# A change to a kernel

A Trainium2 kernel in raw Bass. Each change is traced through the code before it is run; then its result is given, and at the end why.

## The inputs

From the reference program:

~~~python
D_MODEL = 1024
BATCH = 1
SEQ = 512
DEPTH = 2
CHUNK = 64
RMS_EPS = 1e-6
S5_WIDTH = 512
S5_GROUP_CH = 16
S5_GROUPS = S5_WIDTH // S5_GROUP_CH
S5_STATE = 64
ML_HEADS = 4
ML_HEAD_DIM = 128
ML_WIDTH = ML_HEADS * ML_HEAD_DIM
ML_CONV = 4
AB_IN = S5_WIDTH + 3 * ML_WIDTH
AB_OUT = S5_WIDTH + ML_WIDTH
SWA_Q_HEADS = 16
SWA_KV_HEADS = 2
SWA_GROUP = SWA_Q_HEADS // SWA_KV_HEADS
SWA_HEAD_DIM = 64
SWA_WINDOW = 128
SWA_WIN_CHUNKS = SWA_WINDOW // CHUNK
SWA_QKV = (SWA_Q_HEADS + 2 * SWA_KV_HEADS) * SWA_HEAD_DIM
N_REL_BUCKETS = 32
REL_MAX_DIST = 128
D_FF = 2816
FFN_CONV = 3
N_EVEN = (DEPTH + 1) // 2
N_ODD = DEPTH // 2
kernel_name = 'hybrid_s5_mlstm_swa_convffn'
~~~

The reference program's inputs, by name, type and shape:

~~~text
x: float32 [1, 512, 1024]
rel_bias: float32 [32, 16]
norm_mix_g: float32 [2, 1024]
norm_ffn_g: float32 [2, 1024]
norm_final_g: float32 [1024]
ffn_w_up: float32 [2, 1024, 5632]
ffn_conv_w: float32 [2, 3, 2816]
ffn_conv_b: float32 [2, 2816]
ffn_w_down: float32 [2, 2816, 1024]
ab_w_in: float32 [1, 1024, 2048]
s5_log_dt: float32 [1, 32]
s5_a_re: float32 [1, 32, 64]
s5_a_im: float32 [1, 32, 64]
s5_b_re: float32 [1, 32, 64, 16]
s5_b_im: float32 [1, 32, 64, 16]
s5_c_re: float32 [1, 32, 16, 64]
s5_c_im: float32 [1, 32, 16, 64]
s5_d: float32 [1, 512]
s5_w_glu: float32 [1, 512, 512]
ml_conv_w: float32 [1, 4, 512]
ml_conv_b: float32 [1, 512]
ml_w_q: float32 [1, 4, 128, 128]
ml_w_k: float32 [1, 4, 128, 128]
ml_w_gates: float32 [1, 1536, 8]
ml_b_gates: float32 [1, 8]
ml_norm_g: float32 [1, 512]
ab_w_out: float32 [1, 1024, 1024]
swa_w_qkv: float32 [1, 1024, 1280]
swa_b_qkv: float32 [1, 1280]
swa_sinks: float32 [1, 16]
swa_w_o: float32 [1, 1024, 1024]
~~~

## The kernel

This version passes the check below. Parts that the changes do not touch are left out, as marked.

~~~python
from contextlib import ExitStack
import numpy as np
import concourse.bass as bass
from concourse import mybir
P = 128
SEQ = 512
DM = 1024
KB = DM // P
D_FF = 2816
FJ = D_FF // P
HEADS = 4
SB = SEQ // P
GROUPS, GCH, STATE = 32, 16, 64
PAIRS = GROUPS // 2
CH = P // GCH
NCH = SEQ // CH
SUP = 8
HALF_CH = NCH // 2
QH, AHD, WIN = 16, 64, 64
NC = SEQ // WIN
KW = 2 * WIN + 1
EPS = 1e-6
DEN_SCALE = EPS * P / DM
NUM_BANK = (6, 0, 6, 0)
EXPM_LOG = 10
T_IN, T_QK = 0, 12
T_O = 13
T_GLU = 17
T_YB = 19
T_YA = 21
T_OUT = 23
T_UP = [27, 113]
T_DN = [T_UP[0] + 2 * FJ, T_UP[1] + 2 * FJ]
T_QKV = T_DN[0] + 3 * KB
NQKV = 10
T_WO = T_QKV + NQKV
T_END = T_DN[1] + 3 * KB
assert T_WO + KB == T_UP[1] and T_END % 2 == 1
O_IN, O_O, O_GLU, O_OUT = 0, 12, 16, 20
O_UP = [28, 98]
O_DN = [O_UP[0] + 2 * FJ, O_UP[1] + 2 * FJ]
O_QKV = O_DN[0] + KB
O_WO = O_QKV + NQKV
assert O_WO + KB == O_UP[1]
RAWS, RING = 2, 4
IN_BANK = (0, 1, 2, 3, 4, 5, 6, 0, 1, 2, 3, 0, 1, 2, 3, 0)
QK_BANK = (1, 2, 3, 0)
E_WIDTH = tuple(SEQ - P * s for s in range(SB))
E_AT = tuple(sum(E_WIDTH[:s]) for s in range(SB))
COLS = {}
def _col(name, n):
    COLS[name] = (sum(w for _, w in COLS.values()), n)
for _n, _w in (("g_mix0", KB), ("g_ffn0", KB), ("g_mix1", KB), ("g_ffn1", KB), ("g_fin", KB),
               ("fw0", 4 * FJ), ("fw1", 4 * FJ), ("mlw", 4 * HEADS), ("mlb", HEADS), ("mlg", HEADS),
               ("bqkv", NQKV), ("sink", QH // 2), ("bgate", 1), ("ddiag", GROUPS),
               ("ldt", PAIRS), ("are", PAIRS), ("aim", PAIRS), ("wg", 12 * 8), ("selg", 8)):
    _col(_n, _w)
NCOL = sum(w for _, w in COLS.values())
OUT_TILES = [T_YA, T_YA, T_YA + 1, T_YA + 1] + [T_OUT + k for k in range(4)]
OUT_SPLITS = [None, T_YA + RING, None, T_YA + 1 + RING] + [T_OUT + k + RING for k in range(4)]
WO_TILES = [T_WO + m for m in range(KB)]
WO_SPLITS = [T_WO + m + RING for m in range(KB)]
ITEMS = 2 * KB
WO_FIRST = {14: ((0, 0), (1, 0), (2, 0), (0, 1), (1, 1)), 15: ((2, 1), (3, 0), (3, 1), (0, 2), (1, 2)),
            16: ((2, 2), (3, 2), (0, 3), (1, 3), (2, 3)), 17: ((3, 3), (0, 4), (1, 4), (2, 4), (3, 4)),
            18: ((0, 5), (1, 5), (2, 5), (3, 5))}
def used_count(t):
    return t + 1 if t < T_QK else t if t < T_GLU else t - 2
class Steps:
    def __init__(self, sem):
        self.sem, self.n, self.i, self.per = sem, 0, None, 0
    def up(self, ins):
        ins.then_inc(self.sem, 1)
        self.n += 1
    def value(self):
        return self.n if self.i is None else self.i * self.per + self.n
    def enter(self, i, per):
        self.i, self.per, self.base = i, per, self.n
    def leave(self, iters):
        assert self.n - self.base == self.per, (self.n - self.base, self.per)
        self.i, self.n = None, self.base + self.per * iters
def build(nc, wstream, xT, params, bc, consts, band, outT, u_scratch):
    f32, f32r = mybir.dt.float32, mybir.dt.float32r
    ACT, ALU, AX = mybir.ActivationFunctionType, mybir.AluOpType, mybir.AxisListType
    ctx = ExitStack()
    def sem(name):
        return ctx.enter_context(nc.semaphore(name))
    top = [nc.sbuf_base + (-nc.sbuf_base) % 64]
    def at(name, shape, offset, dt=f32):
        return nc.alloc_sbuf_tensor_at(name, shape, dt, offset=offset)
    def size(shape):
        return (int(np.prod(shape[1:])) * 4 + 63) // 64 * 64
    def sb(name, shape, dt=f32):
        o = top[0]
        top[0] += size(shape)
        return at(name, shape, o, dt)
# ... lines 97 to 111 left out
    prm = sb("prm", [P, NCOL + 1])
    def col(name, j=0, parts=P):
        o = COLS[name][0] + j
        return prm[0:parts, o:o + 1]
    def cols(name, parts=P):
        o, n = COLS[name]
        return prm[0:parts, o:o + n]
    base = top[0]
    end = nc.sbuf_usable_end
    def plan(*items, start=base):
        o, out = start, []
        for name, shape, dt in items:
            out.append(at(name, shape, o, dt))
            o += size(shape)
        assert o <= end, (items[0][0], o - end)
        return out
# ... lines 128 to 135 left out
    (ff, gg, qT, kT, uc, uperm, xchi, xclo, sigo, xs, ksb) = plan(
        ("ff", F4, f32), ("gg", F4, f32), ("qT", [P, HEADS, SEQ], f32), ("kT", [P, HEADS, SEQ], f32),
        ("uc", [P, GROUPS, NCH], f32), ("uperm", [P, 4, SEQ], f32),
        ("xchi", [P, 4, SEQ], f32r), ("xclo", [P, 4, SEQ], f32r), ("sigo", [P, 4, SEQ], f32),
        ("xs", [P, 2, PAIRS, NCH], f32), ("ksb", [P, GROUPS, GCH], f32))
    gg_at = base + size(F4)
    m1_at = base + 2 * size(F4)
    v_at = m1_at + 3 * 8192
    xc_at = v_at + 8192
    sigo_at = xc_at + 2 * 8192
    toep = at("toep", [P, CH, GROUPS, GCH], gg_at)
    gtmp = at("gtmp", [P, 2, PAIRS, GCH], base)
    gsig = at("gsig", [P, 4, SEQ], base)
# ... lines 149 to 167 left out
    tail = sigo_at + 8192 + size([P, 2, PAIRS, NCH]) + 2048
    bcp, xpad, cacc, xcf, ptmp, sm, qq, acol, turn = plan(
        ("bcp", [P, 4, PAIRS * GCH], f32), ("xpad", [P, 3 + SEQ], f32), ("cacc", [P, SEQ], f32),
        ("xcf", [P, SEQ], f32), ("ptmp", [P, 4, 256], f32), ("sm", [P, 40, PAIRS], f32),
        ("qq", [P, 2, SUP, 2 * PAIRS], f32), ("acol", [P, SB, HEADS], f32),
        ("turn", [P, 2, PAIRS, HALF_CH], f32), start=tail)
    pt_at = tail + 4096 + 2112 + 2 * 2048
    ebuf = at("ebuf", [P, sum(E_WIDTH)], tail + 4096)
    tprod = at("tprod", [P, 2, PAIRS, HALF_CH], gg_at)
    uprod = at("uprod", [P, 2, PAIRS, HALF_CH], gg_at + 4096)
    xr = at("xr", [P, 2, 2, PAIRS, HALF_CH], gg_at + 8192)
    kt = at("kt", [P, SEQ], tail + 4096)
    skipb = at("skipb", [GCH, SEQ], ssum_at - 2048)
    rtmp = at("rtmp", [P, 2, 2, PAIRS, GCH], tail + 4096 + 2112)
    fre, fim = ff[:, 0, :, :], ff[:, 1, :, :]
    gre, gim = gg[:, 0, :, :], gg[:, 1, :, :]
    (aq, akd, avT, vwin, bandsb, sbuf2, pbuf, ptb, ohi, olo, st) = plan(
        ("aq", [P, 8, SEQ], f32), ("akd", [P, 2, WIN + SEQ], f32), ("avT", [P, WIN + SEQ], f32),
        ("vwin", [P, NC, P], f32), ("bandsb", [P, 8, P], f32), ("sbuf2", [P, 2, 4, KW], f32),
        ("pbuf", [P, 4, 4, KW], f32), ("ptb", [P, 2, SEQ], f32), ("ohi", [P, 8, SEQ], f32r),
        ("olo", [P, 8, SEQ], f32r), ("st", [P, 4, 3, 4], f32))
    assert base + 5 * 16384 + 4096 <= h_at
    outb = at("outb", [P, KB, SEQ], xn_at)
    bank = [ctx.enter_context(nc.psum_tensor(f"bank{b}", [P, SEQ], f32)) for b in range(8)]
    raw_in = [sem(f"raw_in{s}") for s in range(RAWS)]
    half_in = [sem(f"half_in{t}") for t in range(RING)]
    gain_in, half_hi, half_lo = sem("gain_in"), sem("half_hi"), sem("half_lo")
    hi_done, lo_done = sem("hi_done"), sem("lo_done")
    tile_used = sem("tile_used")
    out_freed = sem("out_freed")
    params_in, con_in, bc_in, band_in = sem("params_in"), sem("con_in"), sem("bc_in"), sem("band_in")
    x_in = [sem(f"x_in{k}") for k in range(KB)]
    consts_set = sem("consts_set")
    pads_set = sem("pads_set")
    sq_done, acc_done = sem("sq_done"), sem("acc_done")
    mean_done, rstd_done, rms_done = sem("mean_done"), sem("rstd_done"), sem("rms_done")
    xhi_done, xlo_done = sem("xhi_done"), sem("xlo_done")
# ... lines 205 to 240 left out
    kdup_in = sem("kdup_in")
    qkv_done, vwin_ready, vwin_copied = sem("qkv_done"), sem("vwin_ready"), sem("vwin_copied")
    asc_ready, asc_read, asc_done, aexp_done, anorm_done, apt_ready, apt_copied, ao_ready = (sem(n) for n in (
        "asc_ready", "asc_read", "asc_done", "aexp_done", "anorm_done", "apt_ready", "apt_copied", "ao_ready"))
    asum_inv = sem("asum_inv")
    out_done, out_saved = sem("out_done"), sem("out_saved")
    half_ready, half_added, half_squared, half_mean, half_log, half_factor = (sem(n) for n in (
        "half_ready", "half_added", "half_squared", "half_mean", "half_log", "half_factor"))
    HALF = [slice(0, SEQ // 2), slice(SEQ // 2, SEQ)]
# ... lines 250 to 252 left out
    def wait_tile_used(eng, t):
        if isinstance(t, tuple):
            eng.wait_ge(tile_used, t[1] * t[2] + used_count(t[0]))
        elif t == T_QK:
            eng.wait_ge(qk_ready, 8)
        elif t in (T_GLU, T_GLU + 1):
            eng.wait_ge(glu_ready, 2 * (t - T_GLU + 1))
        else:
            eng.wait_ge(tile_used, used_count(t))
    @block.sync
    def _(sp):
# ... lines 264 to 283 left out
        def load(t, s, need):
            sp.wait_ge(lo_done, need)
            sp.dma_start(raw[:, s, :], wstream[t]).then_inc(raw_in[s], 16)
        def loads(t0, t1):
            with sp.Fori(t0 // 2, t1 // 2) as r:
                need0, need1 = sp.snap(r * 2 - 1), sp.snap(r * 2)
                sp.wait_ge(lo_done, need0)
                sp.dma_start(raw[:, 0, :], pairs_of[r, 0]).then_inc(raw_in[0], 16)
                sp.wait_ge(lo_done, need1)
                sp.dma_start(raw[:, 1, :], pairs_of[r, 1]).then_inc(raw_in[1], 16)
# ... lines 294 to 301 left out
        def gather(s):
            src = u_scratch.rearrange("m (g i) s c -> i (m g) s c", i=GCH)[:, :, CH - 1 - s, :]
            sp.dma_start(uc[s * GCH:(s + 1) * GCH, :, :], src).then_inc(u_back, 16)
# ... lines 305 to 324 left out
        sp.wait_ge(tile_used, used_count(T_DN[0] + 3 * KB - 1))
        sp.dma_start(bandsb[:, :, :], band).then_inc(band_in, 16)
        loads(T_QKV + 5, T_QKV + 7)
        sp.wait_ge(qkv_done, 1)
        sp.dma_start(akd[AHD:P, 0, WIN:], akd[0:AHD, 0, WIN:]).then_inc(kdup_in, 16)
        sp.dma_start(akd[0:AHD, 1, WIN:], akd[AHD:P, 1, WIN:]).then_inc(kdup_in, 16)
        loads(T_QKV + 7, T_END - 1)
        load(T_END - 1, 0, T_END - 2)
# ... lines 333 to 338 left out
    def _(pool):
        steps = Steps(pool_step)
        G = nc.gpsimd
        def do(ins):
            steps.up(ins)
        def settle():
            pool.wait_ge(pool_step, steps.value())
# ... lines 346 to 351 left out
        def sum_squares(first):
            for m in range(KB):
                add_square(KB * first + m, m)
        def add_square(n, m):
            pool.wait_ge(sq_done, n + 1)
            if m == 0:
                pool.wait_ge(mean_done, n // KB)
                G.tensor_copy(ssum[:, :], sq[:, m % 2, :]).then_inc(acc_done, 1)
            else:
                pool.wait_ge(acc_done, n)
                G.tensor_tensor(ssum[:, :], ssum[:, :], sq[:, m % 2, :], ALU.add).then_inc(acc_done, 1)
# ... lines 363 to 368 left out
        def tt(o, a, b, op):
            do(G.tensor_tensor(o, a, b, op))
        def ts(o, a, s1, op0, s2=None, op1=ALU.bypass):
            if s2 is None:
                do(G.tensor_scalar(o, a, s1, None, op0))
            else:
                do(G.tensor_scalar(o, a, s1, s2, op0, op1))
        def both(ap):
            return ap.unsqueeze(1).to_broadcast([P, 2] + list(ap.shape)[1:])
        def product(a, b0, b1, t=Tt, u=Uu):
            tt(t, a, both(b0), ALU.mult)
            tt(u, a, both(b1), ALU.mult)
            settle()
# ... lines 382 to 429 left out
        BB = bcp[:, 0:2, :].rearrange("p r (a b) -> p r a b", b=GCH)
        def wide(ap):
            return ap.unsqueeze(1).unsqueeze(3).to_broadcast([P, 2, PAIRS, GCH])
        def g_step(s, src, br, bi, last=None):
            tt(T5, src, wide(br), ALU.mult)
            tt(U5, src, wide(bi), ALU.mult)
            settle()
            tt(gg[:, 0, :, s * GCH:(s + 1) * GCH], T5[:, 0], U5[:, 1], ALU.subtract)
            ins = G.tensor_tensor(gg[:, 1, :, s * GCH:(s + 1) * GCH], T5[:, 1], U5[:, 0], ALU.add)
            steps.up(ins) if last is None else ins.then_inc(last, 1)
            if last is None:
                settle()
# ... lines 442 to 446 left out
        for n in (1, 2, 4):
# ... lines 448 to 453 left out
            ins = G.tensor_tensor(qq[:, 1, n:2 * n, :], Tq[:, 1, 0:n, :], Uq[:, 0, 0:n, :], ALU.add)
            ins.then_inc(q_done, 1) if n == 4 else steps.up(ins)
            if n < 4:
                settle()
# ... lines 458 to 489 left out
        CC = bcp[:, 2:4, :].rearrange("p r (a b) -> p r a b", b=GCH)
# ... lines 491 to 502 left out
        G.tensor_tensor(skipb[:, :].rearrange("p (g i) -> p g i", i=GCH),
                        ident[0:GCH, 0:GCH].unsqueeze(1).to_broadcast([GCH, GROUPS, GCH]),
                        cols("ddiag", GCH).unsqueeze(2).to_broadcast([GCH, GROUPS, GCH]),
                        ALU.mult).then_inc(skip_set, 1)
        def turned_by(dst, src, back):
            tt(tprod[:, :, :, :], src, turn[:, 0:1, :, :].to_broadcast([P, 2, PAIRS, HALF_CH]), ALU.mult)
            tt(uprod[:, :, :, :], src, turn[:, 1:2, :, :].to_broadcast([P, 2, PAIRS, HALF_CH]), ALU.mult)
            settle()
            tt(dst[:, 0], tprod[:, 0], uprod[:, 1], ALU.add if back else ALU.subtract)
            return G.tensor_tensor(dst[:, 1], tprod[:, 1], uprod[:, 0], ALU.subtract if back else ALU.add)
# ... lines 513 to 515 left out
        for b in range(2):
            turned_by(xr[:, b], part[b], True).then_inc(turned, 1)
            pool.wait_ge(turned, b + 1)
            settle()
# ... lines 520 to 550 left out
    def _(act):
        steps = Steps(act_step)
        A = nc.scalar.activation
        def split_hi(t, i=0, per=0):
            act.wait_ge(raw_in[t % RAWS], i * (8 * per) + 16 * (t // RAWS + 1))
            if t >= RING:
                wait_tile_used(act, (t - RING, i, per) if per else t - RING)
            A(whi[:, t % RING, :], raw[:, t % RAWS, :], ACT.Copy).then_inc(hi_done, 1)
        def square(src, n, slot, i=0, per=0):
            if n >= 2:
                act.wait_ge(acc_done, i * per + n - 1)
            A(sq[:, slot, :], src, ACT.Square).then_inc(sq_done, 1)
# ... lines 563 to 575 left out
        def row_factor(n):
            act.preload_act_table_set("natural_log_exp_and_others")
            act.wait_ge(mean_done, n + 1)
            if n:
                act.wait_ge(out_freed, (0, O_GLU, O_DN[0], O_WO)[n])
            A(rstd[:, :], bank[7][:, :], ACT.Ln, bias=prm[:, NCOL:NCOL + 1]).then_inc(rms_done, 1)
            act.wait_ge(rms_done, n + 1)
            A(rstd[:, :], rstd[:, :], ACT.Exp, scale=-0.5).then_inc(rstd_done, 1)
# ... lines 584 to 586 left out
        for k in range(KB):
            act.wait_ge(x_in[k], 16)
            A(xhi[:, k, :], xin[:, k, :], ACT.Copy, scale=col("g_mix0", k)).then_inc(xhi_done, 1)
            t, part = k // 2, slice(512 * (k % 2), 512 * (k % 2) + 512)
            act.wait_ge(raw_in[t % RAWS] if k % 2 else half_in[t], 16 * (t // RAWS + 1) if k % 2 else 16)
            A(whi[:, t, part], raw[:, t % RAWS, part], ACT.Copy).then_inc(hi_done if k % 2 else half_hi, 1)
            if k == 0:
                act.wait_ge(params_in, 16)
                A(sm[:, 39, :], cols("ldt"), ACT.Exp).then_inc(dt_done, 1)
        for m in range(KB):
            square(xin[:, m, :], m, m % 2)
# ... lines 598 to 626 left out
        for b in range(8):
            act.wait_ge(m1_ready, b + 1)
            dst = (m1re if b < 4 else m1im)[:, 4 * (b % 4):4 * (b % 4) + 4, :]
            A(dst, bank[4 + b % 4][:, :].rearrange("p (j q) -> p j q", q=P), ACT.Copy).then_inc(m1_copied, 1)
        act.wait_ge(k_ready, 1)
        A(kt[:, :], bank[3][:, :], ACT.Copy).then_inc(kt_copied, 1)
# ... lines 633 to 659 left out
        def decay(hd, s):
            act.wait_ge(nmb_ready, hd + 1)
            if hd:
                act.wait_ge(w_done, SB * (hd - 1) + s + 1)
            A(ebuf[:, E_AT[s]:E_AT[s] + E_WIDTH[s]], bank[2][:, P * s:], ACT.Exp, bias=acol[:, s, hd:hd + 1]).then_inc(e_done, 1)
        def head_squares(hd):
            act.wait_ge(w_used, SB * (hd + 1))
            if hd:
                act.wait_ge(hms_ready, hd)
            A(hsq[:, :], bank[NUM_BANK[hd]][:, :], ACT.Square).then_inc(hsq_done, 1)
            if hd >= 2:
                act.wait_ge(yb_done, hd - 1)
            A(dsq[:, hd % 2, :], bank[NUM_BANK[hd] + 1][:, :], ACT.Square, scale=DEN_SCALE ** 0.5).then_inc(dsq_done, 1)
        def head_factor(hd):
            act.wait_ge(hms_added, hd + 1)
            steps.up(A(dsq[:, hd % 2, :], dsq[:, hd % 2, :], ACT.Ln, scale=float(DM // P)))
            act.wait_ge(act_step, steps.value())
            A(dsq[:, hd % 2, :], dsq[:, hd % 2, :], ACT.Exp, scale=-0.5).then_inc(hfac_done, 1)
        def head_hi(hd):
            act.wait_ge(o_scaled, hd + 1)
            A(xhi[:, 4 + hd, :], hb[:, hd % 2, :], ACT.Copy).then_inc(ybhi_done, 1)
        def s5_output(q):
            act.wait_ge(y_ready, q + 1)
            A(ysb[:, q // 2, :, 4 * (q % 2):4 * (q % 2) + 4, :].rearrange("p t j i -> p j t i"),
              bank[6 + q % 2][:, :].rearrange("p (j t i) -> p j t i", t=CH, i=GCH), ACT.Copy).then_inc(y_copied, 1)
        def s5_gelu(half):
            for k in range(2):
                act.wait_ge(yt_ready, 2 * half + k + 1)
                A(ga[:, 2 * half:2 * half + 2, 256 * k:256 * k + 256].rearrange("p f (t c) -> p t f c", c=NCH),
                  bank[2 + k][:, :].rearrange("p (t f c) -> p t f c", f=2, c=NCH),
                  ACT.Gelu_apprx_tanh).then_inc(gelu_done, 1)
            act.wait_ge(gelu_done, 2 * half + 2)
            for m in (2 * half, 2 * half + 1):
                A(xhi[:, m, :], ga[:, m, :], ACT.Copy).then_inc(gahi_done, 1)
# ... lines 694 to 726 left out
        def gate(m):
            act.wait_ge(glu_ready, m + 1)
            A(gsig[:, m, :], bank[4 + m][:, :], ACT.Sigmoid).then_inc(glusig_done, 1)
        def gated_hi(m):
            act.wait_ge(out_freed, O_GLU + m + 1)
            A(xhi[:, m, :], yaf[:, m, :], ACT.Copy).then_inc(yahi_done, 1)
# ... lines 733 to 741 left out
        def fresh_hi(g, m):
            A(xhi[:, m, :], h[:, m, :], ACT.Copy, scale=col(g, m)).then_inc(xhi_done, 1)
        def freed_hi(g, b):
            act.wait_ge(x_free, b + 1)
            fresh_hi(g, b)
        def mixed_squares(splits, o0, n, g):
            for m in range(KB - 1):
                if splits[m]:
                    split_hi(splits[m])
                act.wait_ge(out_freed, o0 + m + 1)
                square(h[:, m, :], KB * n + m, m % 2)
            for b in range(KB - 1):
                freed_hi(g, b)
            act.wait_ge(out_freed, o0 + KB)
            fresh_hi(g, KB - 1)
            square(h[:, KB - 1, :], KB * n + KB - 1, (KB - 1) % 2)
            split_hi(splits[KB - 1])
        def attended_squares(splits, o0, n, g):
            for m in range(KB):
                if m < KB - 1:
                    split_hi(splits[m])
                act.wait_ge(out_freed, o0 + m + 1)
                fresh_hi(g, m)
                square(h[:, m, :], KB * n + m, m % 2)
            split_hi(splits[KB - 1])
# ... lines 767 to 803 left out
        def item_exp(w):
            act.wait_ge(asc_done, w + 1)
            if w >= 4:
                act.wait_ge(apt_ready, w - 3)
            for j in range(4):
                ins = A(pbuf[:, w % 4, j, :], sbuf2[:, w % 2, j, :], ACT.Exp, bias=st[:, w % 4, 0, j:j + 1],
                        accum_out=st[:, w % 4, 1, j:j + 1])
            ins.then_inc(aexp_done, 1)
        def item_probs(v):
            act.wait_ge(apt_ready, v + 1)
            if v >= 2:
                act.wait_ge(ao_ready, v - 1)
            A(ptb[:, v % 2, :], bank[6][:, :], ACT.Copy).then_inc(apt_copied, 1)
        def item_hi(v):
            act.wait_ge(ao_ready, v + 1)
            A(ohi[:, v // 2, 256 * (v % 2):256 * (v % 2) + 256], bank[7][:, 0:256], ACT.Copy).then_inc(ohi_done, 1)
        for m in range(3):
            split_hi(T_QKV + m + RING)
            if m == 1:
                for b in range(2):
                    act.wait_ge(vwin_ready, b + 1)
                    A(vwin[:, 4 * b:4 * b + 4, :], bank[4 + b][:, :].rearrange("p (c v) -> p c v", v=P),
                      ACT.Copy).then_inc(vwin_copied, 1)
        for s in range(ITEMS + 3):
            if 2 <= s < ITEMS + 2:
# ... lines 829 to 840 left out
    def _(dve):
        steps = Steps(dve_step)
        V = nc.vector
        def settle():
            dve.wait_ge(dve_step, steps.value())
        def split_lo(t, i=0, per=0):
            dve.wait_ge(hi_done, i * per + (t + 1))
            V.tensor_tensor(wlo[:, t % RING, :], raw[:, t % RAWS, :], whi[:, t % RING, :].bitcast(f32),
                            ALU.subtract).then_inc(lo_done, 1)
        def operand_lo(src, g, k, m):
            dve.wait_ge(xhi_done, KB * k + m + 1)
            V.scalar_tensor_tensor(out=xlo[:, m, :], in0=src[:, m, :], scalar=col(g, m),
                                   in1=xhi[:, m, :].bitcast(f32), op0=ALU.mult,
                                   op1=ALU.subtract).then_inc(xlo_done, 1)
# ... lines 855 to 880 left out
        def wide(ap):
            return ap.unsqueeze(1).unsqueeze(3).to_broadcast([P, 2, PAIRS, GCH])
        t5, u5 = gtmp, bank[5][:, :].rearrange("p (r j i) -> p r j i", r=2, i=GCH)
        qp = bank[4][:, 0:2 * SUP * PAIRS].rearrange("p (r k j) -> p r k j", r=2, j=PAIRS)
        def g_step(s):
            steps.up(V.tensor_tensor(t5[:, :, :, :], gg[:, :, :, 0:GCH], wide(qp[:, 0, s - 1, :]), ALU.mult))
            steps.up(V.tensor_tensor(u5, gg[:, :, :, 0:GCH], wide(qp[:, 1, s - 1, :]), ALU.mult))
            settle()
            part = slice(s * GCH, (s + 1) * GCH)
            steps.up(V.tensor_tensor(gg[:, 0, :, part], t5[:, 0], u5[:, 1], ALU.subtract))
            V.tensor_tensor(gg[:, 1, :, part], t5[:, 1], u5[:, 0], ALU.add).then_inc(g_mid, 1)
            settle()
            dve.wait_ge(g_mid, s)
        c2 = bcp[:, 2:4, :].rearrange("p r (j i) -> p r j i", i=GCH)
        def turned_half(n):
            b, r = n // 2, n % 2
            dve.wait_ge(radius_set, 1)
            dve.wait_ge(turned, b + 1)
            if b:
                dve.wait_ge(carry_done, 1)
            x = xr[:, b, r, :, :].rearrange("p j c -> p (j c)")
            V.tensor_tensor_scan(x, bank[1][:, :], x, 0.0, ALU.mult, ALU.add).then_inc(turned_scan, 1)
# ... lines 903 to 905 left out
        def read_out(s, q, u):
            steps.up(V.tensor_tensor(rtmp[:, 0], c2, wide(q[:, 0, s, :]), ALU.mult))
            steps.up(V.tensor_tensor(u, c2, wide(q[:, 1, s, :]), ALU.mult))
            settle()
            part = slice(s * GCH, (s + 1) * GCH)
            steps.up(V.tensor_tensor(ff[:, 0, :, part], rtmp[:, 0, 0], u[:, 1], ALU.add))
            V.tensor_tensor(ff[:, 1, :, part], rtmp[:, 0, 1], u[:, 0], ALU.subtract).then_inc(f_done, 1)
            settle()
            dve.wait_ge(f_done, s + 1)
        def out_gate(m):
            wait_tile_used(dve, T_O + m)
            V.tensor_tensor(sigo[:, m, :], bank[IN_BANK[O_O + m]][:, :], rstd[:, :], ALU.mult).then_inc(out_freed, 1)
        def conv_lo(m):
            dve.wait_ge(xchi_done, m + 1)
            V.tensor_tensor(xclo[:, m, :], xcf[:, :], xchi[:, m, :].bitcast(f32),
                            ALU.subtract).then_inc(xclo_done, 1)
# ... lines 922 to 976 left out
        dve.wait_ge(gates_ready, 1)
        V.tensor_scalar(g8[:, :], bank[0][0:104, :], col("bgate", 0, 104), None, ALU.add).then_inc(gates_copied, 1)
        for step in range(2, 5):
            read_out(step, qr, ur)
# ... lines 981 to 986 left out
        V.scalar_tensor_tensor(out=lf[:, :], in0=bank[1][0:HEADS, :], scalar=0.0, in1=lf[:, :],
                               op0=ALU.min, op1=ALU.subtract).then_inc(min_done, 1)
# ... lines 989 to 996 left out
        settle()
        V.tensor_scalar(nmrow[:, :], lf[:, :], -1.0, None, ALU.mult).then_inc(rows_done, 1)
        V.tensor_tensor(fcum[:, :], lf[:, :], fcum[:, :], ALU.add).then_inc(sum_rows, 1)
        out_gate(1)
# ... lines 1001 to 1010 left out
        def weights(k):
            hd, s = k // SB, k % SB
            dve.wait_ge(e_done, k + 1)
            diag = ebuf[:, E_AT[s]:E_AT[s] + P]
            steps.up(V.scalar_tensor_tensor(out=diag, in0=diag, scalar=1.0, in1=tri, op0=ALU.min, op1=ALU.mult))
            settle()
            dve.wait_ge(sc_ready, k + 1)
            if k >= 2:
                dve.wait_ge(w_used, k - 1)
            V.scalar_tensor_tensor(out=wbuf[:, k % 2, 0:SEQ - P * s], in0=bank[4 + k % 2][:, 0:SEQ - P * s],
                                   scalar=float(P) ** -0.5, in1=ebuf[:, E_AT[s]:E_AT[s] + E_WIDTH[s]],
                                   op0=ALU.mult, op1=ALU.mult).then_inc(w_done, 1)
        def head_gate(hd):
            dve.wait_ge(hsq_done, hd + 1)
            if hd >= 2:
                dve.wait_ge(yb_done, hd - 1)
            dve.wait_ge(sigo_done, hd + 1)
            V.scalar_tensor_tensor(out=hb[:, hd % 2, :], in0=bank[NUM_BANK[hd]][:, :], scalar=col("mlg", hd),
                                   in1=sigo[:, hd, :], op0=ALU.mult, op1=ALU.mult).then_inc(num_gated, 1)
            dve.wait_ge(emb_ready, hd + 1)
            dve.wait_ge(dsq_done, hd + 1)
            V.scalar_tensor_tensor(out=dsq[:, hd % 2, :], in0=bank[3][:, :], scalar=DEN_SCALE,
                                   in1=dsq[:, hd % 2, :], op0=ALU.mult, op1=ALU.max).then_inc(floor_done, 1)
        def head_sum(hd):
            dve.wait_ge(hms_ready, hd + 1)
            dve.wait_ge(floor_done, hd + 1)
            V.tensor_tensor(dsq[:, hd % 2, :], dsq[:, hd % 2, :], bank[3][:, :], ALU.add).then_inc(hms_added, 1)
        def head_scale(hd):
            dve.wait_ge(num_gated, hd + 1)
            dve.wait_ge(hfac_done, hd + 1)
            V.tensor_tensor(hb[:, hd % 2, :], hb[:, hd % 2, :], dsq[:, hd % 2, :], ALU.mult).then_inc(o_scaled, 1)
        def head_lo(hd):
            dve.wait_ge(ybhi_done, hd + 1)
            V.tensor_tensor(xlo[:, 4 + hd, :], hb[:, hd % 2, :], xhi[:, 4 + hd, :].bitcast(f32),
                            ALU.subtract).then_inc(yb_done, 1)
# ... lines 1046 to 1074 left out
        def gated_lo(m):
            dve.wait_ge(yahi_done, m + 1)
            V.tensor_tensor(xlo[:, m, :], yaf[:, m, :], xhi[:, m, :].bitcast(f32),
                            ALU.subtract).then_inc(ya_done, 1)
        def gated(m):
            dve.wait_ge(glusig_done, m + 1)
            V.tensor_tensor(yaf[:, m, :].rearrange("p (c s) -> p c s", s=CH),
                            ga[:, m, :].rearrange("p (s c) -> p c s", s=CH),
                            gsig[:, m, :].rearrange("p (s c) -> p c s", s=CH), ALU.mult).then_inc(out_freed, 1)
# ... lines 1084 to 1095 left out
        def add_residual(tiles, o0, m):
            wait_tile_used(dve, tiles[m])
            V.tensor_tensor(h[:, m, :], h[:, m, :], bank[(o0 + m) % 4][:, :], ALU.add).then_inc(out_freed, 1)
# ... lines 1099 to 1113 left out
        def attended_residual(tiles, splits, o0, g, n):
            for m in range(KB):
                add_residual(tiles, o0, m)
                if m < KB - 1:
                    split_lo(splits[m])
                dve.wait_ge(out_freed, o0 + m + 1)
                operand_lo(h, g, n, m)
            split_lo(splits[KB - 1])
            dve.wait_ge(rstd_done, n + 1)
        def mlp(l):
# ... lines 1124 to 1129 left out
                    def tap(k):
                        o = COLS[fw][0] + FJ * k + jj
                        return prm[:, bass.ds(i * 2 + o, 1)]
# ... lines 1133 to 1177 left out
            else:
                down(0, False)
                down(1, True)
                wait_tile_used(dve, T_DN[1] + 3 * 6 + 2)
                V.tensor_tensor(h[:, KB - 2, :], h[:, KB - 2, :], bank[(O_DN[1] + 6) % 4][:, :],
# ... lines 1183 to 1187 left out
        dve.wait_ge(rstd_done, 3)
        V.memset(akd[:, :, 0:WIN], 0.0)
        steps.up(V.memset(avT[:, 0:WIN], 0.0))
        def qkv_tile(m):
            wait_tile_used(dve, T_QKV + m)
            src = bank[(O_QKV + m) % 4]
            if m == 0:
                for f in range(2):
                    r = slice(AHD * f, AHD * f + AHD)
                    ins = V.tensor_tensor(akd[r, f, WIN:], src[r, :], rstd[r, :], ALU.mult)
                    if f == 0:
                        steps.up(ins)
                ins.then_inc(out_freed, 1)
                settle()
                dve.wait_ge(out_freed, O_QKV + 1)
                for f in range(2):
                    r = slice(AHD * f, AHD * f + AHD)
                    ins = V.tensor_scalar(akd[r, f, WIN:], akd[r, f, WIN:], col("bqkv")[r, :], None, ALU.add)
                ins.then_inc(qkv_done, 1)
                return
            dst = avT[:, WIN:] if m == 1 else aq[:, m - 2, :]
            V.tensor_tensor(dst, src[:, :], rstd[:, :], ALU.mult).then_inc(out_freed, 1)
            dve.wait_ge(out_freed, O_QKV + m + 1)
            V.tensor_scalar(dst, dst, col("bqkv", m), None, ALU.add).then_inc(qkv_done, 1)
        def scores(w):
            pair, part = w // 2, w % 2
            s4 = sbuf2[:, w % 2, :, 0:KW - 1]
            nmx = st[:, w % 4, 0, :]
            dve.wait_ge(asc_ready, w + 1)
            if w >= 2:
                dve.wait_ge(aexp_done, w - 1)
            steps.up(V.tensor_copy(sbuf2[:, w % 2, :, KW - 1], col("sink", pair).to_broadcast([P, 4])))
            V.scalar_tensor_tensor(
                out=s4, in0=bank[4 + w % 2][:, :].rearrange("p (j k) -> p j k", k=P), scalar=float(AHD) ** -0.5,
                in1=bandsb[:, pair:pair + 1, :].to_broadcast([P, 4, P]), op0=ALU.mult,
                op1=ALU.add).then_inc(asc_read, 1)
            dve.wait_ge(asc_read, w + 1)
            if part == 0:
                steps.up(V.memset(s4[:, 0, 0:WIN], -1e30))
            settle()
            steps.up(V.tensor_reduce(nmx, sbuf2[:, w % 2, :, :], AX.X, ALU.max))
            settle()
            V.tensor_scalar(nmx, nmx, -1.0, None, ALU.mult).then_inc(asc_done, 1)
        def invert(w):
            dve.wait_ge(aexp_done, w + 1)
            V.reciprocal(st[:, w % 4, 2, :], st[:, w % 4, 1, :]).then_inc(asum_inv, 1)
        def item_lo(v):
            part = slice(256 * (v % 2), 256 * (v % 2) + 256)
            dve.wait_ge(ohi_done, v + 1)
            V.tensor_tensor(olo[:, v // 2, part], bank[7][:, 0:256], ohi[:, v // 2, part].bitcast(f32),
                            ALU.subtract).then_inc(olo_done, 1)
        for m in range(3):
            qkv_tile(m)
            split_lo(T_QKV + m + RING)
        dve.wait_ge(band_in, 16)
        for s in range(ITEMS + 4):
            if 1 <= s < ITEMS + 1:
# ... lines 1245 to 1257 left out
        def add_half(hf):
            dve.wait_ge(half_ready, hf + 1)
            V.tensor_tensor(h[:, KB - 1, HALF[hf]], h[:, KB - 1, HALF[hf]], last_bank[hf][:, HALF[hf]],
                            ALU.add).then_inc(half_added, 1)
        def scale_half(hf, ms):
            dve.wait_ge(half_factor, hf + 1)
            for m in ms:
                V.scalar_tensor_tensor(out=outb[:, m, HALF[hf]], in0=h[:, m, HALF[hf]], scalar=col("g_fin", m),
                                       in1=rstd[:, HALF[hf]], op0=ALU.mult, op1=ALU.mult).then_inc(out_done, 1)
        add_half(0)
# ... lines 1268 to 1274 left out
    def _(pe):
        MM = nc.tensor.matmul
        def block3(dst, slot, b, rhi, rlo, start, stop):
            wh, wl = whi[:, slot, b * P:(b + 1) * P], wlo[:, slot, b * P:(b + 1) * P]
            MM(dst, wh, rhi, start=start, stop=False)
            MM(dst, wh, rlo, start=False, stop=False)
            return MM(dst, wl, rhi, start=False, stop=stop)
        def product(t, o, i=0, per=0, fresh=None, frees=False):
            pe.wait_ge(lo_done, i * per + (t + 1))
            if o >= 4:
                pe.wait_ge(out_freed, i * per + (o - 3))
            for b in range(KB):
                if fresh is not None:
                    pe.wait_ge(fresh[0], fresh[1] + b + 1)
                ins = block3(bank[o % 4][:, :], t % RING, b, xhi[:, b, :], xlo[:, b, :], b == 0, b == KB - 1)
                if frees and b < KB - 1:
                    ins.then_inc(x_free, 1)
            ins.then_inc(tile_used, 1)
        def mean(n):
            pe.wait_ge(acc_done, KB * (n + 1))
            MM(bank[7][:, :], mean_w[:, :], ssum[:, :], start=True, stop=True).then_inc(mean_done, 1)
        def transpose(dst, src, k):
            return nc.tensor.transpose(dst, src, ident[0:k, 0:k])
        pe.wait_ge(consts_set, 1)
# ... lines 1299 to 1309 left out
        def project(t, o):
            pe.wait_ge(lo_done, t + 1)
            need = max([k + 1 for k in range(o) if IN_BANK[k] == IN_BANK[o]] + [0])
            if need:
                pe.wait_ge(out_freed, need)
            for b in range(KB):
                ins = block3(bank[IN_BANK[o]][:, :], t % RING, b, xhi[:, b, :], xlo[:, b, :],
                             b == 0, b == KB - 1)
            ins.then_inc(tile_used, 1)
# ... lines 1319 to 1322 left out
        for b in range(8):
# ... lines 1324 to 1328 left out
            block3(bank[QK_BANK[hd]][:, :], T_QK % RING, b, xchi[:, hd, :], xclo[:, hd, :], True,
                   True).then_inc(qk_ready, 1)
        pe.wait_ge(k_evac, 1)
        project(T_O, O_O)
        def s5_in_turned(b):
            if b >= 4:
                pe.wait_ge(m1_copied, b - 3)
            for k in range(4):
                ins = transpose(bank[4 + b % 4][:, k * P:(k + 1) * P],
                                (gre if b < 4 else gim)[:, 4 * (b % 4) + k, :], P)
            ins.then_inc(m1_ready, 1)
# ... lines 1340 to 1378 left out
        for half in (1, 0):
            MM(bank[half][0:HEADS, :], cols("selg", 104)[:, 4 * half:4 * half + HEADS], g8[:, :],
               start=True, stop=True).then_inc(fsel_ready, 1)
        pe.wait_ge(kt_copied, 1)
        pe.wait_ge(vtok_copied, HEADS)
# ... lines 1384 to 1392 left out
        def broadcast_max(hd):
            if hd:
                pe.wait_ge(e_done, SB * hd)
            MM(bank[2][:, :], ident[0:HEADS, hd:hd + 1].to_broadcast([HEADS, P]), nmrow[:, :],
               start=True, stop=True).then_inc(nmb_ready, 1)
        def broadcast_floor(hd):
            if hd:
                pe.wait_ge(hms_added, hd)
            r = slice(32, 32 + HEADS)
            MM(bank[3][:, :], ident[r, 32 + hd:33 + hd].to_broadcast([HEADS, P]), emrow[r, :],
               start=True, stop=True).then_inc(emb_ready, 1)
        def head_scores(k):
            hd, s = k // SB, k % SB
            if k >= 2:
                pe.wait_ge(w_done, k - 1)
            MM(bank[4 + k % 2][:, 0:SEQ - P * s], kT[:, hd, s * P:(s + 1) * P], qT[:, hd, s * P:],
               start=True, stop=True).then_inc(sc_ready, 1)
        def mean_square(hd):
            pe.wait_ge(hsq_done, hd + 1)
            pe.wait_ge(floor_done, hd + 1)
            MM(bank[3][:, :], mean_w[:, :], hsq[:, :], start=True, stop=True).then_inc(hms_ready, 1)
        def s5_output(q):
            if q >= 2:
# ... lines 1416 to 1427 left out
        def s5_transposes(half):
            pe.wait_ge(y_copied, 2 * half + 2)
            for k in range(2):
                if half:
                    pe.wait_ge(gelu_done, k + 1)
                for t in range(4 * k, 4 * k + 4):
                    src = ysb[:, half, t, :, :].rearrange("p j i -> p (j i)")
                    ins = transpose(bank[2 + k][:, (t % 4) * P:(t % 4 + 1) * P], src, P)
                ins.then_inc(yt_ready, 1)
# ... lines 1437 to 1444 left out
        for hd in range(HEADS):
            for s in range(SB):
# ... lines 1447 to 1454 left out
                MM(bank[NUM_BANK[hd]][:, P * s:], vtok[:, hd, s, :], w, start=s == 0, stop=s == SB - 1)
                MM(bank[NUM_BANK[hd] + 1][:, P * s:], ones[:, :], w, start=s == 0, stop=s == SB - 1).then_inc(w_used, 1)
                if k + 2 < SB * HEADS:
                    head_scores(k + 2)
# ... lines 1459 to 1478 left out
        def glu_block(b, m):
            ins = block3(bank[4 + m][:, :], (T_GLU + m // 2) % RING, 4 * (m % 2) + b, xhi[:, b, :],
                         xlo[:, b, :], b == 0, b == 3)
            if b == 3:
                ins.then_inc(glu_ready, 1)
# ... lines 1484 to 1519 left out
        def mlp(l):
            for s in range(4):
                product(T_UP[l] + s, O_UP[l] + s, fresh=(xlo_done, KB * (1 + 2 * l)) if s == 0 else None)
                if s == 0:
                    mean(1 + 2 * l)
# ... lines 1525 to 1528 left out
            def down(i, m):
                pe.wait_ge(out_freed, i * 4 + (O_DN[l] + m - 3))
                for part, ks in enumerate(parts):
                    t = T_DN[l] + 3 * m + part
                    pe.wait_ge(lo_done, i * 12 + (t + 1))
                    for k in ks:
                        if k == 0 or k == FJ - 2:
                            pe.wait_ge(alo_done, FJ * (l + 1) - (2 if k == 0 else 0))
                        ins = block3(bank[(O_DN[l] + m) % 4][:, :], t % RING, k - ks[0], ahi[:, k, :],
                                     alo[:, k, :], k == 0, k == FJ - 1)
                    ins.then_inc(tile_used, 1)
# ... lines 1540 to 1559 left out
        def last_mean(hf):
            if hf == 0:
                pe.wait_ge(acc_done, KB * 5 - 1)
                pe.wait_ge(rms_done, 4)
            MM(bank[7 - hf][:, HALF[hf]], mean_w[:, :], ssum[:, HALF[hf]], start=True, stop=False)
            pe.wait_ge(half_squared, hf + 1)
            MM(bank[7 - hf][:, HALF[hf]], mean_w[:, :], sq[:, (KB - 1) % 2, HALF[hf]], start=False,
               stop=True).then_inc(half_mean, 1)
        mlp(0)
        for m in range(3):
            product(T_QKV + m, O_QKV + m, fresh=(xlo_done, 2 * KB) if m == 0 else None)
            if m == 0:
                mean(2)
        pe.wait_ge(qkv_done, 2)
        for b in range(2):
            for k in range(4):
                c = 4 * b + k
                ins = transpose(bank[4 + b][:, k * P:(k + 1) * P], avT[:, c * WIN:c * WIN + P], P)
            ins.then_inc(vwin_ready, 1)
        def item_scores(w):
            pair, part = w // 2, w % 2
            if w < 2:
                pe.wait_ge(vwin_copied, w + 1)
                pe.wait_ge(kdup_in, 32)
            else:
                pe.wait_ge(asc_read, w - 1)
            pe.wait_ge(qkv_done, pair + 3)
            for k in range(4):
                c = 4 * part + k
                for hf in range(2):
                    r = slice(AHD * hf, AHD * hf + AHD)
                    ins = MM(bank[4 + w % 2][r, k * P:(k + 1) * P], aq[r, pair, WIN * c:WIN * (c + 1)],
                             akd[r, pair // 4, WIN * c:WIN * c + P], start=True, stop=True)
            ins.then_inc(asc_ready, 1)
        def item_probs(v):
            pe.wait_ge(anorm_done, v + 1)
            if v:
                pe.wait_ge(apt_copied, v)
            for k in range(4):
                ins = transpose(bank[6][:, k * P:(k + 1) * P], pbuf[:, v % 4, k, 0:P], P)
            ins.then_inc(apt_ready, 1)
        def item_out(v):
            pair, part = v // 2, v % 2
            pe.wait_ge(apt_copied, v + 1)
            if v:
                pe.wait_ge(olo_done, v)
            else:
                pe.wait_ge(rms_done, 3)
            kv = pair // 4
            for k in range(4):
                for hf in range(2):
                    ins = MM(bank[7][AHD * hf:AHD * hf + AHD, k * WIN:(k + 1) * WIN],
                             vwin[:, 4 * part + k, AHD * kv:AHD * kv + AHD],
                             ptb[:, v % 2, k * P + AHD * hf:k * P + AHD * hf + WIN], start=True, stop=True)
            ins.then_inc(ao_ready, 1)
        def wo_block(m, b):
            t, o = T_WO + m, O_WO + m
            if b == 0:
                pe.wait_ge(lo_done, t + 1)
                pe.wait_ge(out_freed, o - 3)
            pe.wait_ge(olo_done, 2 * b + 2)
            return block3(bank[o % 4][:, :], t % RING, b, ohi[:, b, :], olo[:, b, :], b == 0, b == KB - 1)
        for s in range(ITEMS + 3):
            if s < 14:
                m = 3 + s // 2
                t, o = T_QKV + m, O_QKV + m
                if s % 2 == 0:
                    pe.wait_ge(lo_done, t + 1)
                    pe.wait_ge(out_freed, o - 3)
                for b in range(4 * (s % 2), 4 * (s % 2) + 4):
                    ins = block3(bank[o % 4][:, :], t % RING, b, xhi[:, b, :], xlo[:, b, :], b == 0, b == KB - 1)
                if s % 2:
# ... lines 1632 to 1651 left out
def _tile(w):
    k = w.shape[0] // P
    return w.reshape(k, P, P).transpose(1, 0, 2).reshape(P, k * P)
def _tiles(w):
    return [_tile(w[:, c:c + P]) for c in range(0, w.shape[1], P)]
def _columns(v):
    return v.reshape(-1, P).T
def _bucket():
    rel = (np.arange(2 * WIN)[None, :] - WIN) - np.arange(WIN)[:, None]
    n = np.abs(rel)
    scaled = np.log(np.maximum(n, 1) / 8) / np.log(128 / 8) * 8
    large = np.minimum(8 + scaled.astype(np.int32), 15)
    return (rel > 0).astype(np.int32) * 16 + np.where(n < 8, n, large)
def kernel(**inputs):
# ... lines 1666 to 1669 left out
    stream = _tiles(a["ab_w_in"][0])
    first = np.stack(stream[0:4]).reshape(4, P, 4, 2, P)
    stream[0:4] = list(first.transpose(2, 1, 3, 0, 4).reshape(4, P, KB * P))
    blocks = [a["ml_w_q"][0][h] for h in range(HEADS)] + [a["ml_w_k"][0][h] for h in range(HEADS)]
    stream.insert(T_QK, np.concatenate(blocks, axis=1))
    order = np.arange(4 * P).reshape(2, CH, 2, GCH).transpose(0, 2, 1, 3).reshape(4 * P)
    glu = _tiles(a["s5_w_glu"][0][order][:, order])
    out = _tiles(np.concatenate([a["ab_w_out"][0][order], a["ab_w_out"][0][4 * P:]], axis=0))
    half = 4 * P
    stream += [np.concatenate(glu[2 * k:2 * k + 2], axis=1) for k in range(2)]
    stream += [np.concatenate([w[:, half:] for w in out[2 * k:2 * k + 2]], axis=1) for k in range(2)]
    stream += [np.concatenate([w[:, :half] for w in out[2 * k:2 * k + 2]], axis=1) for k in range(2)]
    stream += out[4:]
    def mlp(l):
        up = _tiles(a["ffn_w_up"][l])
        out = []
        for j in range(FJ):
            out += [up[j], up[FJ + j]]
        for w in _tiles(a["ffn_w_down"][l]):
            for k0, k1 in ((0, 8), (8, 15), (15, FJ)):
                part = w[:, k0 * P:k1 * P]
                out.append(np.concatenate([part, np.zeros((P, (8 - k1 + k0) * P), f32)], axis=1))
        return out
    stream += mlp(0)
    wqkv = a["swa_w_qkv"][0]
    bqkv = a["swa_b_qkv"][0]
    nq = QH * AHD
    order = np.concatenate([np.arange(nq, nq + 4 * AHD), np.arange(nq)])
    stream += _tiles(wqkv[:, order])
    stream += _tiles(a["swa_w_o"][0])
# ... lines 1700 to 1702 left out
    def pairs(v):
        v = v.reshape((PAIRS, P) + v.shape[2:])
        return np.moveaxis(v, 0, 1)
    prm = np.zeros((P, NCOL), f32)
    def put(name, v):
        o, n = COLS[name]
        assert v.shape[1] == n, name
        prm[:v.shape[0], o:o + n] = v
    put("g_mix0", _columns(a["norm_mix_g"][0]))
    put("g_mix1", _columns(a["norm_mix_g"][1]))
    put("g_ffn0", _columns(a["norm_ffn_g"][0]))
    put("g_ffn1", _columns(a["norm_ffn_g"][1]))
    put("g_fin", _columns(a["norm_final_g"]))
    for l in range(2):
        put("fw%d" % l, np.concatenate([_columns(a["ffn_conv_w"][l][k]) for k in range(3)]
                                       + [_columns(a["ffn_conv_b"][l])], axis=1))
    put("mlw", np.stack([_columns(a["ml_conv_w"][0][k]) for k in range(4)], axis=2).reshape(P, 4 * HEADS))
    put("mlb", _columns(a["ml_conv_b"][0]))
    put("mlg", _columns(a["ml_norm_g"][0]))
    put("bqkv", _columns(bqkv[order]))
    put("sink", np.repeat(a["swa_sinks"][0].reshape(QH // 2, 2).T, WIN, axis=0))
    put("bgate", a["ml_b_gates"][0].reshape(8, 1))
    put("ddiag", a["s5_d"][0].reshape(GROUPS, GCH).T)
    put("selg", (np.arange(P)[:, None] % 32 == np.arange(8)[None, :]).astype(f32))
    put("ldt", pairs(np.repeat(a["s5_log_dt"][0][:, None], STATE, axis=1)))
    put("are", pairs(a["s5_a_re"][0]))
    put("aim", pairs(a["s5_a_im"][0]))
    put("wg", a["ml_w_gates"][0].reshape(12, P, 8).transpose(1, 0, 2).reshape(P, 96))
    bc = np.stack([pairs(a["s5_b_re"][0]), pairs(a["s5_b_im"][0]),
                   pairs(a["s5_c_re"][0].transpose(0, 2, 1)), pairs(a["s5_c_im"][0].transpose(0, 2, 1))], axis=1)
    bc = np.ascontiguousarray(bc.reshape(P, 4, PAIRS * GCH))
    consts = np.stack([np.eye(P, dtype=f32), np.triu(np.ones((P, P), f32))], axis=1)
    band = a["rel_bias"][_bucket()]
    band = band.transpose(2, 0, 1).reshape(QH // 2, 2 * WIN, 2 * WIN).transpose(1, 0, 2)
    xT = a["x"][0].T.reshape(KB, P, SEQ).transpose(1, 0, 2)
    nc = bacc.Bacc("TRN2", target_bir_lowering=False, num_devices=1)
    dt = mybir.dt.float32
    arrays = {"wstream": wstream, "xT": xT, "params": prm, "bc": bc, "consts": consts, "band": band}
    arrays = {k: np.ascontiguousarray(v) for k, v in arrays.items()}
    aps = {k: nc.dram_tensor(k, v.shape, dt, kind="ExternalInput").ap() for k, v in arrays.items()}
    outT = nc.dram_tensor("outT", (P, KB, SEQ), dt, kind="ExternalOutput").ap()
    u_scratch = nc.dram_tensor("u_scratch", (4, P, CH, NCH), dt, kind="Internal").ap()
    build(nc, **aps, outT=outT, u_scratch=u_scratch)
    r = run_bass_kernel_spmd(nc, [arrays], core_ids=[0])
    out = r.results[0]["outT"]
    return np.ascontiguousarray(out.transpose(2, 1, 0).reshape(1, SEQ, DM))
~~~

## The check

Each version is built for the chip and then run in the instruction-level simulator with its race detector on. The run must end, and the outputs must be finite and agree with the reference within bounds. A version can fail by a data race, a semaphore race, a deadlock, NaN or inf, wrong values, a read of memory that it has not written, or a refusal by the build. The simulator fills memory that was never written with NaN and refuses most reads of bytes that still belong to an earlier tile.

## Change 1, to the kernel above

~~~diff
--- before.py
+++ after.py
@@ -52,7 +52,7 @@
     COLS[name] = (sum(w for _, w in COLS.values()), n)
 for _n, _w in (("g_mix0", KB), ("g_ffn0", KB), ("g_mix1", KB), ("g_ffn1", KB), ("g_fin", KB),
                ("fw0", 4 * FJ), ("fw1", 4 * FJ), ("mlw", 4 * HEADS), ("mlb", HEADS), ("mlg", HEADS),
-               ("bqkv", NQKV), ("sink", QH // 2), ("bgate", 1), ("ddiag", GROUPS),
+               ("bqkv", NQKV), ("sink", QH), ("bgate", 1), ("ddiag", GROUPS),
                ("ldt", PAIRS), ("are", PAIRS), ("aim", PAIRS), ("wg", 12 * 8), ("selg", 8)):
     _col(_n, _w)
 NCOL = sum(w for _, w in COLS.values())
@@ -183,7 +183,7 @@
     gre, gim = gg[:, 0, :, :], gg[:, 1, :, :]
     (aq, akd, avT, vwin, bandsb, sbuf2, pbuf, ptb, ohi, olo, st) = plan(
         ("aq", [P, 8, SEQ], f32), ("akd", [P, 2, WIN + SEQ], f32), ("avT", [P, WIN + SEQ], f32),
-        ("vwin", [P, NC, P], f32), ("bandsb", [P, 8, P], f32), ("sbuf2", [P, 2, 4, KW], f32),
+        ("vwin", [P, NC, P], f32), ("bandsb", [P, QH, P], f32), ("sbuf2", [P, 2, 4, KW], f32),
         ("pbuf", [P, 4, 4, KW], f32), ("ptb", [P, 2, SEQ], f32), ("ohi", [P, 8, SEQ], f32r),
         ("olo", [P, 8, SEQ], f32r), ("st", [P, 4, 3, 4], f32))
     assert base + 5 * 16384 + 4096 <= h_at
@@ -1208,7 +1208,10 @@
             dst = avT[:, WIN:] if m == 1 else aq[:, m - 2, :]
             V.tensor_tensor(dst, src[:, :], rstd[:, :], ALU.mult).then_inc(out_freed, 1)
             dve.wait_ge(out_freed, O_QKV + m + 1)
-            V.tensor_scalar(dst, dst, col("bqkv", m), None, ALU.add).then_inc(qkv_done, 1)
+            if m == 1:
+                V.tensor_scalar(dst, dst, col("bqkv", m), None, ALU.add).then_inc(qkv_done, 1)
+            else:
+                V.tensor_scalar(dst, dst, col("bqkv", m), float(AHD) ** -0.5, ALU.add, ALU.mult).then_inc(qkv_done, 1)
         def scores(w):
             pair, part = w // 2, w % 2
             s4 = sbuf2[:, w % 2, :, 0:KW - 1]
@@ -1216,14 +1219,15 @@
             dve.wait_ge(asc_ready, w + 1)
             if w >= 2:
                 dve.wait_ge(aexp_done, w - 1)
-            steps.up(V.tensor_copy(sbuf2[:, w % 2, :, KW - 1], col("sink", pair).to_broadcast([P, 4])))
-            V.scalar_tensor_tensor(
-                out=s4, in0=bank[4 + w % 2][:, :].rearrange("p (j k) -> p j k", k=P), scalar=float(AHD) ** -0.5,
-                in1=bandsb[:, pair:pair + 1, :].to_broadcast([P, 4, P]), op0=ALU.mult,
-                op1=ALU.add).then_inc(asc_read, 1)
+            steps.up(V.tensor_copy(sbuf2[:, w % 2, :, KW - 1].rearrange("p (h j) -> p h j", j=2),
+                                   cols("sink")[:, 2 * pair:2 * pair + 2].unsqueeze(2).to_broadcast([P, 2, 2])))
+            s4 = s4.rearrange("p (h j) k -> p h j k", j=2)
+            V.tensor_tensor(s4, bank[4 + w % 2][:, :].rearrange("p (h j k) -> p h j k", j=2, k=P),
+                            bandsb[:, 2 * pair:2 * pair + 2, :].unsqueeze(2).to_broadcast([P, 2, 2, P]),
+                            ALU.add).then_inc(asc_read, 1)
             dve.wait_ge(asc_read, w + 1)
             if part == 0:
-                steps.up(V.memset(s4[:, 0, 0:WIN], -1e30))
+                steps.up(V.memset(s4[0:WIN, :, 0, 0:WIN], -1e30))
             settle()
             steps.up(V.tensor_reduce(nmx, sbuf2[:, w % 2, :, :], AX.X, ALU.max))
             settle()
@@ -1587,8 +1591,9 @@
             for k in range(4):
                 c = 4 * part + k
                 for hf in range(2):
-                    r = slice(AHD * hf, AHD * hf + AHD)
-                    ins = MM(bank[4 + w % 2][r, k * P:(k + 1) * P], aq[r, pair, WIN * c:WIN * (c + 1)],
+                    r, o = slice(AHD * hf, AHD * hf + AHD), slice(WIN * (k % 2), WIN * (k % 2) + WIN)
+                    j = 2 * hf + k // 2
+                    ins = MM(bank[4 + w % 2][o, j * P:(j + 1) * P], aq[r, pair, WIN * c:WIN * (c + 1)],
                              akd[r, pair // 4, WIN * c:WIN * c + P], start=True, stop=True)
             ins.then_inc(asc_ready, 1)
         def item_probs(v):
@@ -1608,9 +1613,10 @@
             kv = pair // 4
             for k in range(4):
                 for hf in range(2):
+                    at_p = P * (2 * hf + k // 2) + WIN * (k % 2)
                     ins = MM(bank[7][AHD * hf:AHD * hf + AHD, k * WIN:(k + 1) * WIN],
                              vwin[:, 4 * part + k, AHD * kv:AHD * kv + AHD],
-                             ptb[:, v % 2, k * P + AHD * hf:k * P + AHD * hf + WIN], start=True, stop=True)
+                             ptb[:, v % 2, at_p:at_p + WIN], start=True, stop=True)
             ins.then_inc(ao_ready, 1)
         def wo_block(m, b):
             t, o = T_WO + m, O_WO + m
@@ -1720,7 +1726,7 @@
     put("mlb", _columns(a["ml_conv_b"][0]))
     put("mlg", _columns(a["ml_norm_g"][0]))
     put("bqkv", _columns(bqkv[order]))
-    put("sink", np.repeat(a["swa_sinks"][0].reshape(QH // 2, 2).T, WIN, axis=0))
+    put("sink", np.repeat(a["swa_sinks"][0][None, :], P, axis=0))
     put("bgate", a["ml_b_gates"][0].reshape(8, 1))
     put("ddiag", a["s5_d"][0].reshape(GROUPS, GCH).T)
     put("selg", (np.arange(P)[:, None] % 32 == np.arange(8)[None, :]).astype(f32))
@@ -1733,7 +1739,7 @@
     bc = np.ascontiguousarray(bc.reshape(P, 4, PAIRS * GCH))
     consts = np.stack([np.eye(P, dtype=f32), np.triu(np.ones((P, P), f32))], axis=1)
     band = a["rel_bias"][_bucket()]
-    band = band.transpose(2, 0, 1).reshape(QH // 2, 2 * WIN, 2 * WIN).transpose(1, 0, 2)
+    band = np.concatenate([band.transpose(0, 2, 1)] * 2, axis=0)
     xT = a["x"][0].T.reshape(KB, P, SEQ).transpose(1, 0, 2)
     nc = bacc.Bacc("TRN2", target_bir_lowering=False, num_devices=1)
     dt = mybir.dt.float32
~~~

### Trace

1. Hunks in order.
 - `sink` widens from 8 to 16 columns of `prm`.
 - `bandsb` grows to `[P, QH, P]`, moving `sbuf2`, `pbuf`, `ptb`, `ohi`, `olo`, `st`.
 - `qkv_tile` multiplies the q tiles (m >= 2) by 0.125 after the bias.
 - `scores` views four blocks as (h j), takes two sink columns and two band rows per pair, adds without a scale, and masks partitions 0:64 of block j=0 for both h.
 - `item_scores` writes banks 4/5 at partitions `64*(k%2)`, block `2*hf + k//2`.
 - `item_out` reads `ptb` at `at_p`.
 - The host packs `sink` as [P, 16] and `band` as [128, 16, 128].
 No semaphore is added or removed.

2. Columns and space. NCOL goes from 443 to 451, so `prm` takes 452 * 4 = 1808, rounded to 1856 bytes, against 1792: `base` moves by 64. The attention plan, in bytes:
 - `aq` 16384, `akd` 4608, `avT` 2304, `vwin` 4096, `bandsb` 8192, `sbuf2` 4160
 - `pbuf` 8256, `ptb` 4096, `ohi` 16384, `olo` 16384, `st` 192
 The sum is 85056. The surviving assert `base + 5 * 16384 + 4096 <= h_at` reserves 86016, so the plan still ends 960 bytes below that mark. The placement of `h_at` and of the other overlays is in left-out lines, so the effect of 64 bytes on the whole total cannot be formed.

3. Does the larger `bandsb` land on live MLP bytes? It spans base+27392 to base+35584. Its DMA follows `sp.wait_ge(tile_used, used_count(T_DN[0] + 3 * KB - 1))`, the last down product of layer 0, which itself needs all `alo_done` counts. The DMA writes 16 x 128 floats per partition and the host array has that shape. DVE reads only after `dve.wait_ge(band_in, 16)`. The extra 4096 bytes are covered by the same wait.

4. q scaling. For m=2, `dst = aq[:, 0, :]`, first raw*rstd, then after `out_freed` reaches O_QKV+3, `(dst + bias) * 0.125`. One [P,1] fp32 scalar and one fp32 immediate on an SBUF operand are a legal mix. The matmul then gives 0.125*q.k, equal to the old scaled score, since 0.125 is a power of two. The k tile returns earlier (m == 0) and v (m == 1) takes the unscaled branch. No double scaling: the old `scalar=` factor is gone from `scores`.

5. Layout of scores. Take w=0: pair 0, part 0.
 - k=0,hf=0: partitions 0:64, block 0.
 - k=0,hf=1: partitions 0:64, block 2.
 - k=1,hf=0: partitions 64:128, block 0.
 - k=1,hf=1: partitions 64:128, block 2.
 - k=2,hf=0 and 1: partitions 0:64, blocks 1 and 3.
 - k=3,hf=0 and 1: partitions 64:128, blocks 1 and 3.
 All eight 64x128 regions are covered once. In the (h j) view block 2h+j has h = head and j = k//2, which agrees with `2 * pair:2 * pair + 2` for sink and band. A middle item, w=7, is pair 3 part 1: chunks 4 to 7, heads 6 and 7. The last, w=15, reads sink columns 14:16 and band rows 14:16, inside 16.

6. Host values. `rel_bias[_bucket()]` is [64 q, 128 k, 16]. `transpose(0, 2, 1)` gives [64, 16, 128], and doubling on axis 0 matches both partition halves holding 64 queries. The sink is the same value on every partition, indexed by head. Both agree with step 5.

7. Mask. Only chunk 0 lacks earlier keys: k=0 sits at partitions 0:64, j=0, both h. `s4[0:WIN, :, 0, 0:WIN]` is exactly that, 64 x 2 x 64. It follows the wait on `asc_read`, and `settle()` covers it before the reduce. The add's views have three free dimensions (2, 2, 128), as `wide` operands in `g_step` do, with one PSUM input. The bank is released by `asc_read` as before.

8. Output side. `item_exp` treats each block j with its own per-partition bias and sum, whatever the partition means. Normalisation is in left-out lines and is not guessed at. `item_probs` transposes block j, so keys move to partitions and column 128*j + 64*(k%2) + q holds the query. `at_p = P * (2 * hf + k // 2) + WIN * (k % 2)` for k=3, hf=1 is 384+64 = 448, ending at 512. It matches step 5. `item_out` contracts over all 128 rows and writes partitions 64*hf, unchanged.

9. Is each score matmul still safe beside its neighbour on the PE? The operands `aq[r, ...]` and `akd[r, ...]` start at partition 64*hf, so hf selects the row tile. The output partition selects the column tile. Before, hf chose both: row tile 0 wrote partitions 0:64 and row tile 64 wrote 64:128, so neighbouring row tiles in one bank touched different quadrants. Now k=0,hf=0 is row 0, column 0, bank 4, columns 0:128; the next instruction, k=0,hf=1, is row 64, column 0, bank 4, columns 256:384. Both write quadrants 0 and 1 of bank 4.

10. Does anything separate these two? No wait stands inside the `for k` / `for hf` loops; only the last instruction increments `asc_ready`. PE order gives starts and completions in program order, but the Trainium skill's TensorE page describes matmuls on distinct row groups as running concurrently, starts about 4 ns apart. The Trainium skill's PSUM page says different row tiles may not access one bank at the same time, that software must separate them, and that two such writes to one bank x quadrant raised `PSUM_COLLISION` at 4 or more fp32 columns. These write 128 columns. Disjoint columns do not help, since the bank is the unit. The pattern repeats for k=1 on quadrants 2 and 3, and at every w through 15.

11. Accumulate bits. Each score matmul has `start=True, stop=True` and nothing accumulates, so clearing a neighbour's bits loses no sum. This closes the flags but not the overlap of step 10.

12. Weighing. Arithmetic, indices, waits and the attention plan's space agree. The standing fault is the pair k=0,hf=0 / k=0,hf=1 of `item_scores(0)`: two row tiles writing one bank and the same quadrants with nothing between them. It would be met at the first attention item, in any schedule, as a PSUM bank conflict. The remaining doubt is whether the race detector follows row tiles of one engine. If it does not, finite correct values are expected. The forecast is a data race.

Verdict before the run: it fails with a data race (chance of passing: 36 in 100).

### Result

The version failed with a data race.

~~~text
PsumBankConflict: PSUM bank conflict (core 0): PE WRITE(bank4) and the earlier PE WRITE(bank4) both use PSUM bank 4, partitions 0-31, and nothing orders them: the earlier instruction is PE instruction #2678 and engine PE is only synchronized with PE instructions through #2661. PSUM collision: two Tensor Engine matmuls from different row tiles (stationary operands at SBUF partitions 0 and 64, tiling mode 64x64) write the same PSUM bank quadrant (partitions 0-63 and 0-63) without ordering. The PE array runs different row tiles of one tiling mode concurrently; on trn2 this is NRT error 1004 (PSUM_COLLISION) at 4 or more fp32 columns per matmul and silently wrong sums at 1-2 columns.
Prior Instruction I-5121 :  PE Matmult wait:S[qkv_done]>=3 out=[dt.float32@bank4_set:[[512, 64], [1, 128]]] in=[dt.float32@akd_120_set:[[1152, 64], [1, 128]], dt.float32@aq_119_set:[[4096, 64], [1, 64]]] start_tensor_calc=True stop_tensor_calc=True tile_size=(64, 64) tile_position=(0, 0) 
Current Instruction I-5122 :  PE Matmult out=[dt.float32@bank4_set+256:[[512, 64], [1, 128]]] in=[dt.float32@akd_120_set+73728:[[1152, 64], [1, 128]], dt.float32@aq_119_set+262144:[[4096, 64], [1, 64]]] start_tensor_calc=True stop_tensor_calc=True tile_size=(64, 64) tile_position=(64, 0) 
~~~

## Trying a fix

Step 10 found this fault. I-5121 is k=0, hf=0 of `item_scores(0)` (tile_position (0, 0), `bank4`); I-5122 is k=0, hf=1 (tile_position (64, 0), `bank4`+256), with PE synchronized only through #2661. A completion wait between the two row tiles keeps the new layout; `item_out` contracts over all 128 rows, so it needs none.

~~~diff
--- before.py
+++ after.py
@@ -1217,5 +1217,5 @@
             s4 = sbuf2[:, w % 2, :, 0:KW - 1]
             nmx = st[:, w % 4, 0, :]
-            dve.wait_ge(asc_ready, w + 1)
+            dve.wait_ge(asc_ready, 2 * w + 2)
             if w >= 2:
                 dve.wait_ge(aexp_done, w - 1)
@@ -1589,12 +1589,15 @@
                 pe.wait_ge(asc_read, w - 1)
             pe.wait_ge(qkv_done, pair + 3)
-            for k in range(4):
-                c = 4 * part + k
-                for hf in range(2):
-                    r, o = slice(AHD * hf, AHD * hf + AHD), slice(WIN * (k % 2), WIN * (k % 2) + WIN)
+            for hf in range(2):
+                if hf:
+                    pe.wait_ge(asc_ready, 2 * w + 1)
+                r = slice(AHD * hf, AHD * hf + AHD)
+                for k in range(4):
+                    c = 4 * part + k
+                    o = slice(WIN * (k % 2), WIN * (k % 2) + WIN)
                     j = 2 * hf + k // 2
                     ins = MM(bank[4 + w % 2][o, j * P:(j + 1) * P], aq[r, pair, WIN * c:WIN * (c + 1)],
                              akd[r, pair // 4, WIN * c:WIN * c + P], start=True, stop=True)
-            ins.then_inc(asc_ready, 1)
+                ins.then_inc(asc_ready, 1)
         def item_probs(v):
             pe.wait_ge(anorm_done, v + 1)
~~~

Each item issues four matmuls of row tile 0, waits for their count 2w+1, then issues row tile 64; DVE waits for 2w+2. Within one row tile, the two column tiles use separate quadrants. The bank's next writer waits on `asc_read`. No semaphore or space is added. The risks are a left-out wait on `asc_ready` and wrong values or an overlay conflict that the early stop hid; both look small. Chance of passing: 87 in 100.

The patched version passed the check.

The run confirms that the completion wait removes the conflict and that DVE's doubled count matches the two increments of each item; the patched version was not run on a chip. The patch cures the fault and keeps the change's q scaling, block layout, band, sink and mask. It gives up the overlap of the two row tiles within an item, including pairs such as `k=0, hf=0` and `k=1, hf=1`, whose quadrants differ.

## Why change 1 failed

The Trainium skill's PSUM page gives the rule: two row tiles of one tiling mode may not write one bank × quadrant at once, even in disjoint columns, and queue order does not separate them. The starting kernel was protected because `r` indexed both operands and output, so each row tile had its own quadrants.

A chip would be harmed: that page measured error 1004 at 4 or more fp32 columns, and these matmuls write 128. The failing version itself was not run on a chip.

The trace in hindsight. The forecast of a data race was right, and steps 9 and 10 decided it. One reason in step 10 is too wide: the unit is not the whole bank but the bank × quadrant, or the starting kernel, whose two row tiles also share a bank, would be at fault. Recounted: 443 and 451 columns, 1792 and 1856 bytes, 85056 bytes in the plan, 960 below 86016. Step 12's doubt, whether the detector follows row tiles of one engine, is settled: it does. The later collisions in step 10 (`k=1`, and items through 15) follow from the same lines but were not reached by the failing run. Step 8 left normalisation open because its lines are left out, and step 2 left the overlay total open; the patched version keeps both as the change left them and passes. It also keeps the q scaling of step 4 and the layout, band, sink and mask of steps 5 to 7, so its pass supports that reasoning.

To carry over. When a change moves the output partitions of matmuls that contract over fewer than 128 rows, list row tile, tiling mode, bank and output quadrant for every pair that no completion wait orders, adjacent or not; different row tiles of one tiling mode need different banks or quadrants, or a wait or an explicit drain between them.
